# A change to a kernel

A Trainium2 kernel in Tile for eight cores. Each change is traced through the code before it is run; then its result is given, and at the end why.

## The inputs

From the reference program:

~~~python
D_MODEL = 1024
BATCH = 1
SEQ = 256
DEPTH = 2
N_MIXERS = 2
N_EVEN = (DEPTH + 1) // 2
N_ODD = DEPTH // 2
ALPHA = (2.0 * DEPTH) ** 0.25
BETA_INIT = (8.0 * DEPTH) ** -0.25
LN_EPS = 1e-5
GDN_K_HEADS = 4
GDN_V_HEADS = 8
GDN_HEAD_K = 128
GDN_HEAD_V = 128
GDN_KDIM = GDN_K_HEADS * GDN_HEAD_K
GDN_VDIM = GDN_V_HEADS * GDN_HEAD_V
GDN_CONV = 4
GDN_CHUNK = 64
GDN_QKV = 2 * GDN_KDIM + GDN_VDIM
GDN_IN = GDN_QKV + GDN_VDIM + 2 * GDN_V_HEADS
GDN_EPS = 1e-6
SWA_Q_HEADS = 16
SWA_KV_HEADS = 2
SWA_GROUP = SWA_Q_HEADS // SWA_KV_HEADS
SWA_HEAD_DIM = 64
SWA_WINDOW = 128
SWA_BLOCK = 128
SWA_QDIM = SWA_Q_HEADS * SWA_HEAD_DIM
SWA_KVDIM = SWA_KV_HEADS * SWA_HEAD_DIM
SWA_IN = SWA_QDIM + 2 * SWA_KVDIM
REL_BUCKETS = 32
REL_MAX_DIST = 128
FFN_DIM = 2816
N_EXPERTS = 8
TOP_K = 2
EXPERT_DIM = 3584
kernel_name = 'hybrid_gdn_swa_moe_deepnorm'
~~~

The reference program's inputs, by name, type and shape, before any split over the cores:

~~~text
x: bfloat16 [1, 256, 1024]
a_w_in: bfloat16 [1, 1024, 3088]
a_conv_w: bfloat16 [1, 4, 2048]
a_a_log: bfloat16 [1, 8]
a_dt_bias: bfloat16 [1, 8]
a_norm_w: bfloat16 [1, 128]
a_w_out: bfloat16 [1, 1024, 1024]
b_w_in: bfloat16 [1, 1024, 1280]
b_b_in: bfloat16 [1, 1280]
b_sinks: bfloat16 [1, 16]
b_w_out: bfloat16 [1, 1024, 1024]
rel_bias: bfloat16 [32, 16]
ffn_w_gate: bfloat16 [1, 1024, 2816]
ffn_w_up: bfloat16 [1, 1024, 2816]
ffn_w_down: bfloat16 [1, 2816, 1024]
moe_router: bfloat16 [1, 1024, 8]
moe_w_gate: bfloat16 [1, 8, 1024, 3584]
moe_w_up: bfloat16 [1, 8, 1024, 3584]
moe_w_down: bfloat16 [1, 8, 3584, 1024]
ln_g: bfloat16 [2, 2, 1024]
ln_b: bfloat16 [2, 2, 1024]
~~~

## The kernel

This version passes the check below. Parts that the changes do not touch are left out, as marked.

~~~python
import math
import numpy as np
import ml_dtypes
import concourse.bass as bass
from concourse import mybir
from concourse.dve_ops import TENSOR_MUL_SAT
BF = mybir.dt.bfloat16
F32 = mybir.dt.float32
I32 = mybir.dt.int32
AF = mybir.ActivationFunctionType
ALU = mybir.AluOpType
SYNC = mybir.DependencyInfo(mybir.DependencyClass.Sync, mybir.DependencyReason.DATA)
G8 = [list(range(8))]
A3 = ("core_a", "core_b", "hbm")
ALPHA = 4.0 ** 0.25
NEG = -1.0e30
FMAX = 3.3895313892515355e38
def input_shard_spec():
    return {
        "ffn_w_gate": (None, None, A3),
        "ffn_w_up": (None, None, A3),
        "ffn_w_down": (None, A3, None),
# ... lines 23 to 32 left out
def _consts():
# ... lines 34 to 45 left out
    for k in range(384):
        if 128 <= m[k] <= 255:
            d = dist[k]
            if d < 16:
                bkt = d
            else:
                bkt = 16 + int(np.float32(np.log(np.float32(d) / np.float32(16))) / np.float32(math.log(8)) * np.float32(16))
                bkt = min(bkt, 31)
            oh[bkt, k] = -1
        else:
            oh[32, k] = -NEG
    tri = (i[:, None] <= i[None, :]).astype(float)
    cmask = np.where(i[:, None] <= i[None, :], 0.0, NEG)
    bones = ((i[:, None] % 32) == (i[None, :] % 32)) / 1024.0
    iota = np.broadcast_to(np.arange(256), (128, 256))
    return {
        "A": (np.concatenate([ident, strict], 1), BF),
        "B": (np.concatenate([tri, cmask], 1), F32),
        "C": (offs, BF),
        "D": (bones, F32),
        "E": (np.concatenate([oh, iota], 1), BF),
    }
def kernel(tc, ins, outs):
    _body(tc, ins, outs)
def _body(tc, ins, outs):
    nc = tc.nc
    out = outs[0]
    V, S, T = nc.vector, nc.scalar, nc.tensor
    cn = _consts()
    def bcast(ap, dim, n):
        sh = list(ap.shape)
        return ap.unsqueeze(dim).to_broadcast(sh[:dim] + [n] + sh[dim:])
# ... lines 78 to 84 left out
    ):
        cnt = [0]
        def ps(dt=F32, free=None):
            cnt[0] += 1
            return pp.tile([128, free or (512 if dt == F32 else 1024)], dt, tag="ps", name=f"ps{cnt[0]}")
        def wslot(shape):
            cnt[0] += 1
            return wp.tile(shape, BF, tag="w", name=f"w{cnt[0]}")
        def big(shape=None):
            cnt[0] += 1
            return bp.tile(shape or [128, 8, 256], BF, tag="b", name=f"b{cnt[0]}")
        def const(name):
            arr, dt = cn[name]
            t = kp.tile([128, arr.shape[1]], dt, name="c_" + name)
            npd = ml_dtypes.bfloat16 if dt == BF else np.float32
            d = nc.inline_tensor(np.ascontiguousarray(arr.astype(npd)), name="k_" + name)
            nc.sync.dma_start(out=t[:], in_=d[:])
            return t
        wsrc = kp.tile([128, 512], BF, name="wsrc")
        V.memset(wsrc[:], 0.0)
        scr = kp.tile([128, 1], BF, name="scr")
        V.tensor_copy(out=scr[:], in_=wsrc[:, bass.ds(pidv, 1)])
# ... lines 107 to 110 left out
        wba = kp.tile([128, 8, 16], BF, name="wba")
        cwa = big([4, 2048])
        alog = kp.tile([128, 2], BF, name="alog")
# ... lines 114 to 126 left out
        cC = const("C")
        offs = cC[:].rearrange("p (l i) -> p l i", l=7)
        nc.sync.dma_start(out=win[:, :, 128:256], in_=w_in[:, :, bass.ds(128 * (pid // 2), 128)])
        nc.sync.dma_start(out=win[:, :, 384:512], in_=w_in[:, :, bass.ds(2048 + 128 * pid, 128)])
        normw = kp.tile([128, 128], BF, name="normw")
        nc.sync.dma_start(out=normw[:], in_=ins["a_norm_w"][0:1, :].to_broadcast([128, 128]))
        wo = kp.tile([128, 2, 1024], BF, name="wo")
        nc.sync.dma_start(out=wo[:, 0, :], in_=ins["a_w_out"][0])
        fg = wslot([128, 8, 352])
        fu = wslot([128, 8, 352])
        fd = wslot([128, 3, 1024])
        cD = const("D")
        bones = cD[:]
        xown = kp.tile([128, 256], BF, name="xown")
        lng = kp.tile([128, 4, 256], BF, name="lng")
        lnb = kp.tile([128, 4, 256], BF, name="lnb")
        lg = ins["ln_g"].rearrange("a b d -> (a b) d")
        lb = ins["ln_b"].rearrange("a b d -> (a b) d")
        nc.sync.dma_start(out=xown[:], in_=x[bass.ds(32 * pid, 32), :].rearrange("t (q f) -> q t f", q=4))
        for t, src in ((lng, lg), (lnb, lb)):
            for q in range(4):
                a = src[:, 256 * q:256 * q + 256]
                nc.sync.dma_start(out=t[32 * q:32 * q + 32], in_=a.unsqueeze(0).to_broadcast([32, 4, 256]))
        nc.sync.dma_start(out=fg[:], in_=ins["ffn_w_gate"][0].rearrange("(k p) f -> p k f", p=128))
        nc.sync.dma_start(out=fu[:], in_=ins["ffn_w_up"][0].rearrange("(k p) f -> p k f", p=128))
        fdw = ins["ffn_w_down"][0]
        nc.sync.dma_start(out=fd[:, 0:2, :], in_=fdw[0:256, :].rearrange("(k p) f -> p k f", p=128))
        nc.sync.dma_start(out=fd[0:96, 2, :], in_=fdw[256:352, :])
        bw = wslot([128, 8, 320])
        b_w_in = ins["b_w_in"][0].rearrange("(k p) f -> p k f", p=128)
        kv = pid // 4
        nc.sync.dma_start(out=bw[:, :, 0:128], in_=b_w_in[:, :, bass.ds(128 * pid, 128)])
        nc.sync.dma_start(out=bw[:, :, 128:192], in_=b_w_in[:, :, bass.ds(1024 + 64 * kv, 64)])
        nc.sync.dma_start(out=bw[:, :, 192:256], in_=b_w_in[:, :, bass.ds(1152 + 64 * kv, 64)])
        bb = ins["b_b_in"]
        bqk = kp.tile([128, 2], BF, name="bqk")
        nc.sync.dma_start(out=bqk[:, 0:1], in_=bb[0, bass.ds(128 * pid, 128)].rearrange("(p o) -> p o", o=1))
        nc.sync.dma_start(out=bqk[0:64, 1:2], in_=bb[0, bass.ds(1024 + 64 * kv, 64)].rearrange("(p o) -> p o", o=1))
        nc.sync.dma_start(out=bqk[64:128, 1:2], in_=bb[0, bass.ds(1152 + 64 * kv, 64)].rearrange("(p o) -> p o", o=1))
        nc.sync.dma_start(out=wo[:, 1, :], in_=ins["b_w_out"][0])
        sink = kp.tile([128, 2], BF, name="sink")
        cE = const("E")
        onehot, iota = cE[:, 0:384], cE[:, 384:640]
        nc.sync.dma_start(out=sink[:], in_=ins["b_sinks"][0:1, :].to_broadcast([128, 2]))
        rel = kp.tile([32, 2], BF, name="rel")
        nc.sync.dma_start(out=rel[:], in_=ins["rel_bias"][:, :])
        rout = kp.tile([128, 8, 8], BF, name="rout")
        nc.sync.dma_start(out=rout[:], in_=ins["moe_router"][0].rearrange("(k p) e -> p k e", p=128))
        mhalf = kp.tile([128, 2], F32, name="mhalf")
        V.memset(mhalf[:], -0.5)
        epsr = kp.tile([128, 2], F32, name="epsr")
        V.memset(epsr[:, 0:1], 0.0)
        V.memset(epsr[:, 1:2], 256.0 * 1e-5)
        wps = pw.tile([128, 512], F32, name="wps")
        def warm(n, cols=512):
            for _ in range(n):
                i = T.matmul(wps[:, 0:cols], lhsT=wsrc[:, 0:128], rhs=wsrc[:, 0:cols], start=True, stop=True)
                tc.keep_in_program_order(i)
        def preload(func):
            tc.keep_in_program_order(S.preload_act_table(func))
        def rsqrt(o, i):
            nc.gpsimd.tensor_tensor(out=o, in0=i, in1=mhalf[:, 0:i.shape[1]], op=ALU.pow)
        hm = kp.tile([128, 28, 256], BF, name="hm")
        queue = []
        def pump(n, after=None):
            for _ in range(min(n, len(queue))):
                get, sel, src = queue.pop(0)
                d = nc.sync.dma_start(out=sel(get()), in_=src)
                if after is not None:
                    tc.add_manual_dep(d.ins, after.ins.name, SYNC, reason="paced weight load")
        def lazy(shape, store):
            box = []
            def get():
                if not box:
                    box.append(wslot(shape))
                    store.append(box[0])
                return box[0]
            return get
        wgu, wds = [], []
        mine = [bass.ds(pid % 4 + 4 * e, 1) for e in range(2)]
        mg, mu = (ins[n][0].rearrange("e (k p) f -> p e k f", p=128) for n in ("moe_w_gate", "moe_w_up"))
        md = ins["moe_w_down"][0].rearrange("e (m p) f -> p e m f", p=128)
        for e in range(2):
            for ch in range(7):
                get = lazy([128, 2, 8, 256], wgu)
                queue.append((get, lambda t: t[:, 0].unsqueeze(1), mg[:, mine[e], :, 256 * ch:256 * ch + 256]))
                queue.append((get, lambda t: t[:, 1].unsqueeze(1), mu[:, mine[e], :, 256 * ch:256 * ch + 256]))
        for q in range(4):
            for e in range(2):
                queue.append((lazy([128, 14, 256], wds), lambda t: t[:].unsqueeze(1), md[:, mine[e], :, 256 * q:256 * q + 256]))
        def layer_norm_stage(y_ps, xres, li, last=False, warm_after=10, feed=0, meanwhile=None):
            mp = ps()
            T.matmul(mp[:, 0:2], lhsT=bones, rhs=epsr[:], start=True, stop=False)
            if not last:
                warm(3, 256)
            r = kp.tile([128, 256], F32, name=f"r{li}", tag="lnr")
            st = kp.tile([128, 2, 2], F32, name=f"st{li}")
            sq = kp.tile([128, 256], F32, name=f"sq{li}", tag="lnsq")
            for a in range(2):
                sl = slice(128 * a, 128 * a + 128)
                V.scalar_tensor_tensor(out=r[:, sl], in0=xres[:, sl], scalar=ALPHA, in1=y_ps[:, sl], op0=ALU.mult, op1=ALU.add, accum_out=st[:, a, 0:1])
                S.activation(out=sq[:, sl], in_=r[:, sl], func=AF.Square, accum_out=st[:, a, 1:2])
            for a in range(2):
                T.matmul(mp[:, 0:2], lhsT=bones, rhs=st[:, a, :], start=False, stop=(a == 1))
            if not last:
                warm(8, 256)
            ms = kp.tile([128, 4], F32, name=f"ms{li}")
            V.tensor_copy(out=ms[:, 0:1], in_=mp[:, 0:1])
            V.scalar_tensor_tensor(out=ms[:, 2:3], in0=ms[:, 0:1], scalar=ms[:, 0:1], in1=mp[:, 1:2], op0=ALU.mult, op1=ALU.subtract, reverse1=True)
            rsqrt(ms[:, 3:4], ms[:, 2:3])
            V.scalar_tensor_tensor(out=r[:], in0=r[:], scalar=ms[:, 0:1], in1=lng[:, li, :], op0=ALU.subtract, op1=ALU.mult)
            xb = kp.tile([128, 256], BF, name=f"xb{li}")
            V.scalar_tensor_tensor(out=xb[:], in0=r[:], scalar=ms[:, 3:4], in1=lnb[:, li, :], op0=ALU.mult, op1=ALU.add)
            if last:
                return xb, None, None
            xT = kp.tile([128, 2, 4, 32], BF, name=f"xT{li}")
            for a in range(2):
                tp = ps(BF)
                T.transpose(tp[:, 0:128], xb[:, 128 * a:128 * a + 128], ident)
                o_ = xT[:, a].rearrange("p q t -> p (q t)")
                if a == 0:
                    S.copy(out=o_, in_=tp[:, 0:128])
                else:
                    i = V.tensor_copy(out=o_, in_=tp[:, 0:128])
            pump(feed, i)
            if meanwhile:
                meanwhile()
            warm(warm_after)
            xf = kp.tile([128, 256], F32, name=f"xf{li}")
            V.scalar_tensor_tensor(out=xf[:], in0=r[:], scalar=ms[:, 3:4], in1=lnb[:, li, :], op0=ALU.mult, op1=ALU.add)
            return xb, xT, xf
        A2A = dict(rearrange="R P S F -> S P R F")
        AG = dict(repeat="R p f -> S p R f")
        def scatter_begin():
            return big([128, 2, 8, 128]), big([128, 2, 8, 128])
        def scatter_chunk(pair, partial, c):
            for h in range(2):
                for k in range(2):
                    dp = ps()
                    for j in range(2):
                        partial(dp[:, 128 * j:128 * j + 128], 2 * (2 * k + j) + h, slice(128 * c, 128 * c + 128))
                    o_ = pair[0][:, h, 4 * c:4 * c + 4].rearrange("p r (q t) -> p r q t", q=4)[:, :, 2 * k:2 * k + 2, :]
                    i_ = dp[:, 0:256].rearrange("p (q r t) -> p r q t", q=2, r=4)
                    i = V.tensor_copy(out=o_, in_=i_) if k == 0 else S.copy(out=o_, in_=i_)
            return i
        def scatter_sum(partial, byq=False, feed=0, warm_n=8, pair=None, last=None):
            send, recv = pair or scatter_begin()
            i = last
            for h in range(0 if pair else 2):
                for k in range(2):
                    dp = None if byq else ps()
                    for j in range(2):
                        i_ = ps()[:, 0:256] if byq else dp[:, 256 * j:256 * j + 256]
                        partial(i_, 4 * h + 2 * k + j if byq else 2 * (2 * k + j) + h)
                        if byq:
                            o_ = send[:, h].rearrange("p r (a q t) -> p r a q t", a=2, q=2)[:, :, j, k, :]
                            i_ = i_.rearrange("p (r t) -> p r t", r=8)
                            i = V.tensor_copy(out=o_, in_=i_) if j == 0 else S.copy(out=o_, in_=i_)
                    if not byq:
                        o_ = send[:, h].rearrange("p r (q t) -> p r q t", q=4)[:, :, 2 * k:2 * k + 2, :]
                        i_ = dp[:].rearrange("p (q r t) -> p r q t", q=2, r=8)
                        i = V.tensor_copy(out=o_, in_=i_) if k == 0 else S.copy(out=o_, in_=i_)
            pump(feed, i)
            warm(warm_n)
            with tc.collective(replica_groups=G8, shared_outs=[recv[:]], sems=2) as cc:
                incs = [cc.remote_dma_broadcast_einops(recv[:, a], send[:, a], remote_sem=cc.sems[a], **A2A) for a in range(2)]
                for a in range(2):
                    cc.wait_inc(cc.sems[a], incs[a], acquire=[recv[:, a]])
            y = ps()
            for h in range(2):
                if byq:
                    warm(1 if h else 3)
                for a in range(2 if byq else 1):
                    for s in range(8):
                        if byq:
                            T.matmul(y[64 * h:64 * h + 64, 128 * a:128 * a + 128], lhsT=recv[:, h, s, 64 * a:64 * a + 64], rhs=ident,
                                         start=(s == 0), stop=(s == 7), tile_position=(0, 64 * h))
                        else:
                            T.matmul(y[:, 128 * h:128 * h + 128], lhsT=recv[:, h, s, :], rhs=ident, start=(s == 0), stop=(s == 7))
            return y
        def gather_x(xT):
            recv = big([128, 2, 8, 128])
            with tc.collective(replica_groups=G8, shared_outs=[recv[:]], sems=2) as cc:
                incs = [cc.remote_dma_broadcast_einops(recv[:, a], xT[:, a].rearrange("p q t -> p (q t)"), remote_sem=cc.sems[a], **AG)
                        for a in range(2)]
                for a in range(2):
                    cc.wait_inc(cc.sems[a], incs[a], acquire=[recv[:, a]])
            return recv[:].rearrange("p a r (q t) -> p a r q t", q=4)
        pump(3)
        def proj_partial(rhs, i):
            return lambda o, d, t: T.matmul(o, lhsT=wo[:, i, 128 * d:128 * d + 128], rhs=rhs[:, t], start=True, stop=True)
        with tc.sbuf_pool(name="gdn", bufs=1) as gp:
            def gt(name, shape, dt=BF):
                return gp.tile(shape, dt, name="g_" + name)
# ... lines 321 to 327 left out
            for c in range(2):
                for hf in range(2):
# ... lines 330 to 334 left out
                    if hf == 0:
                        V.tensor_copy(out=o_, in_=i_)
                    else:
                        S.activation(out=o_, in_=i_, func=AF.Copy)
            bap = ps()
            for c in range(2):
# ... lines 341 to 347 left out
            sps = gt("sps", [128, 2], F32)
            tc.keep_in_program_order(S.activation(out=sps[:], in_=lv[:, :, 1], func=AF.Softplus, bias=adtf[:, 1:2]))
            preload(AF.Exp)
            nea = gt("nea", [128, 1], F32)
            tc.keep_in_program_order(S.activation(out=nea[:], in_=adtf[:, 0:1], func=AF.Exp))
            cw = gt("cw", [4, 3, 128])
            for s, e in enumerate((512 + 128 * (pidv // 2), 128 * (pidv // 2), 1024 + 128 * pidv)):
# ... lines 355 to 361 left out
            for j in (0, 1, 2, 3, 8, 9, 10, 11, 4, 5, 6, 7):
                (nc.gpsimd if j >= 4 else V).tensor_scalar(out=dg[:, j, :], in0=ident, scalar1=ccol[:, j:j + 1], scalar2=None, op0=ALU.mult)
            def proj(s):
                p = ps()
                for d in range(8):
                    T.matmul(p[:, 0:256], lhsT=win[:, d, 128 * s:128 * s + 128], rhs=xT[:, d, :], start=(d == 0), stop=(d == 7))
                return p
            def conv_silu2(s, p, name):
                if s == 0:
                    V.tensor_copy(out=cp[:, s, 3:259], in_=p[:, 0:256])
                else:
                    S.copy(out=cp[:, s, 3:259], in_=p[:, 0:256])
                y = ps()
                for j in range(4):
                    T.matmul(y[:, 0:256], lhsT=dg[:, 4 * s + j, :], rhs=cp[:, s, j:j + 256], start=(j == 0), stop=(j == 3))
                th = gt("th" + name, [128, 256])
                S.activation(out=th[:], in_=y[:, 0:256], func=AF.Tanh, scale=0.5)
                s2 = gt("s2" + name, [128, 256])
                V.scalar_tensor_tensor(out=s2[:], in0=th[:], scalar=1.0, in1=y[:, 0:256], op0=ALU.add, op1=ALU.mult)
                return s2
            def sumsq(s2, name):
                sq = gt("sq" + name, [128, 256])
                V.tensor_tensor(out=sq[:], in0=s2[:], in1=s2[:], op=ALU.mult)
                sp = ps()
                for c in range(2):
                    T.matmul(sp[:, c:c + 1], lhsT=sq[:, 128 * c:128 * c + 128], rhs=onec[:], start=True, stop=True)
                return sp
            warm(3)
# ... lines 390 to 404 left out
            dtmp = gt("dtmp", [128, 2, 128], F32)
            V.tensor_tensor(out=dtmp[:], in0=gr_ps[:, 0:256].rearrange("p (c i) -> p c i", c=2), in1=bcast(cmask, 1, 2), op=ALU.add)
            dec = gt("dec", [128, 2, 128])
            for c in range(2):
                S.activation(out=dec[:, c, :], in_=dtmp[:, c, :], func=AF.Exp, bias=gcs[:, 2 + c:3 + c])
            beta = gt("beta", [128, 2], F32)
            S.activation(out=beta[:], in_=lv[:, :, 0], func=AF.Tanh, scale=0.5)
            V.tensor_scalar(out=beta[:], in0=beta[:], scalar1=0.5, scalar2=0.5, op0=ALU.mult, op1=ALU.add)
            decs = gt("decs", [128, 2, 128])
            V.tensor_tensor(out=decs[:], in0=dec[:], in1=bcast(strict, 1, 2), op=ALU.mult)
            kk = ps()
            for c in range(2):
                sl = slice(128 * c, 128 * c + 128)
                T.matmul(kk[:, sl], lhsT=k2[:, sl], rhs=k2[:, sl], start=True, stop=True)
            ksp = sumsq(k2, "k")
            A1 = gt("A1", [128, 2, 128])
            V.tensor_tensor(out=A1[:], in0=kk[:, 0:256].rearrange("p (c i) -> p c i", c=2), in1=decs[:], op=ALU.mult)
            kn = gt("kn", [128, 2], F32)
            V.tensor_scalar(out=kn[:], in0=ksp[:, 0:2], scalar1=4e-6, scalar2=None, op0=ALU.add)
            rn2 = gt("rn2", [128, 2], F32)
            V.reciprocal(out=rn2[:], in_=kn[:])
            bk = gt("bk", [128, 2])
            V.tensor_tensor(out=bk[:], in0=rn2[:], in1=beta[:], op=ALU.mult)
            rnk = gt("rnk", [128, 2], F32)
            rsqrt(rnk[:], kn[:])
            rb = gt("rb", [128, 2], F32)
            nc.gpsimd.tensor_tensor(out=rb[:], in0=rnk[:], in1=beta[:], op=ALU.mult)
            br_ps = ps()
            for c in range(2):
                T.matmul(br_ps[:, 128 * c:128 * c + 128], lhsT=bk[:, c:c + 1].to_broadcast([128, 128]), rhs=ident, start=True, stop=True)
            v2 = conv_silu2(2, vP, "v")
            AT = gt("AT", [128, 2, 128])
            V.tensor_tensor(out=AT[:], in0=A1[:], in1=br_ps[:, 0:256].rearrange("p (c i) -> p c i", c=2), op=ALU.mult)
            ATm = gt("ATm", [128, 2, 7, 128])
            T2 = gt("T2", [128, 2, 2, 128])
            tc.keep_in_program_order(V.tensor_tensor(out=ATm[:, :, 0, :], in0=AT[:], in1=bcast(offs[:, 0, :], 1, 2), op=ALU.mult))
            tc.keep_in_program_order(V.tensor_tensor(out=T2[:, :, 1, :], in0=bcast(ident, 1, 2), in1=ATm[:, :, 0, :], op=ALU.subtract))
            V.tensor_tensor(out=ATm[:, :, 1, :], in0=AT[:], in1=bcast(offs[:, 1, :], 1, 2), op=ALU.mult)
            qP = proj(1)
# ... lines 444 to 448 left out
            for l in range(3, 7):
                nc.gpsimd.tensor_tensor(out=ATm[:, :, l, :], in0=AT[:], in1=bcast(offs[:, l, :], 1, 2), op=ALU.mult)
            M1 = gt("M1", [128, 2, 128])
            side = {}
            def side_q():
                side["q2"] = conv_silu2(1, qP, "q")
            def side_t():
# ... lines 456 to 464 left out
                egr = gt("egr", [128, 128])
                S.activation(out=egr[:], in_=gr_ps[:, 128:256], func=AF.Exp)
                kd0 = gt("kd0", [128, 2], F32)
                S.activation(out=kd0[:, 0:1], in_=gcs[:, 0:1], func=AF.Exp, scale=-1.0, bias=gl0[:, 0:1])
                S.activation(out=kd0[:, 1:2], in_=gcs[:, 1:2], func=AF.Exp)
                nb = gt("nb", [128, 1], F32)
                V.tensor_scalar(out=nb[:], in0=rn2[:, 1:2], scalar1=beta[:, 1:2], scalar2=-1.0, op0=ALU.mult, op1=ALU.mult)
# ... lines 472 to 476 left out
            def side_qk():
                q2 = side["q2"]
                qsp = sumsq(q2, "q")
                qe = gt("qe", [128, 2], F32)
                V.tensor_scalar(out=qe[:], in0=qsp[:, 0:2], scalar1=1.28e-4, scalar2=5.12e-10, op0=ALU.mult, op1=ALU.add)
                qk = ps()
                for c in range(2):
                    sl = slice(128 * c, 128 * c + 128)
                    T.matmul(qk[:, sl], lhsT=k2[:, sl], rhs=q2[:, sl], start=True, stop=True)
                AQ = gt("AQ", [128, 2, 128])
                V.tensor_tensor(out=AQ[:], in0=qk[:, 0:256].rearrange("p (c i) -> p c i", c=2), in1=dec[:], op=ALU.mult)
# ... lines 488 to 492 left out
            def part_z(n):
                for c, d in zmm[:n]:
                    T.matmul(zp[:, 128 * c:128 * c + 128], lhsT=xT[:, d, 128 * c:128 * c + 128], rhs=win[:, d, 384:512], start=(d == 0), stop=(d == 7))
                del zmm[:n]
            def side_z():
                thz = gt("thz", [128, 256])
                S.activation(out=thz[:], in_=zp[:, 0:256], func=AF.Tanh, scale=0.5)
                zs = gt("zs", [128, 2, 128], F32)
                V.scalar_tensor_tensor(out=zs[:].rearrange("p c i -> p (c i)"), in0=thz[:], scalar=1.0, in1=zp[:, 0:256], op0=ALU.add, op1=ALU.mult)
                V.scalar_tensor_tensor(out=zs[:], in0=zs[:], scalar=0.5, in1=bcast(normw[:], 1, 2), op0=ALU.mult, op1=ALU.mult)
                side["zs"] = zs
            sides = [None, side_q, side_t, side_qk, None, side_z, None]
            for l in range(1, 7):
                m1p = []
                for c in range(2):
                    mp = ps()
                    T.matmul(mp[:, 0:128], lhsT=ATm[:, c, l, :], rhs=T2[:, c, 0, :], start=True, stop=True)
                    m1p.append(mp)
                part_z(4)
                xps = []
                for c in range(2):
                    if c == 0:
                        S.activation(out=M1[:, c, :], in_=m1p[c][:, 0:128], func=AF.Copy, scale=-1.0)
                    else:
                        V.tensor_scalar(out=M1[:, c, :], in0=m1p[c][:, 0:128], scalar1=-1.0, scalar2=None, op0=ALU.mult)
                    xp = ps()
                    if l < 6:
                        T.matmul(xp[:, 0:128], lhsT=T2[:, c, 1, :], rhs=ident, start=True, stop=False)
                        T.matmul(xp[:, 0:128], lhsT=T2[:, c, 1, :], rhs=M1[:, c, :], start=False, stop=True)
                    T.matmul(xp[:, 128:256], lhsT=T2[:, c, 0, :], rhs=ident, start=True, stop=False)
                    T.matmul(xp[:, 128:256], lhsT=M1[:, c, :], rhs=T2[:, c, 1, :], start=False, stop=True)
                    xps.append(xp)
                lo = 0 if l < 6 else 1
                V.tensor_copy(out=T2[:, 0, lo:2, :], in_=xps[0][:, 128 * lo:256].rearrange("p (n i) -> p n i", i=128))
                S.copy(out=T2[:, 1, lo:2, :], in_=xps[1][:, 128 * lo:256].rearrange("p (n i) -> p n i", i=128))
# ... lines 528 to 542 left out
            vnp = ps()
            T.matmul(vnp[:, 0:128], lhsT=T2[:, 1, 1, :], rhs=vb[:, 1, :], start=True, stop=False)
            T.matmul(vnp[:, 0:128], lhsT=nwt[:], rhs=s1[:], start=False, stop=True)
            vn = gt("vn", [128, 128])
            V.tensor_copy(out=vn[:], in_=vnp[:, 0:128])
            oP = ps()
            T.matmul(oP[:, 0:128], lhsT=AQ[:, 0, :], rhs=u0[:], start=True, stop=True)
            oQ = ps()
            T.matmul(oQ[:, 0:128], lhsT=qd[:], rhs=s1[:], start=True, stop=False)
            T.matmul(oQ[:, 0:128], lhsT=AQ[:, 1, :], rhs=vn[:], start=False, stop=True)
            osq = gt("osq", [128, 2, 128])
            oss = gt("oss", [128, 2], F32)
            og = gt("og", [128, 2, 128])
            otp = ps(BF)
            osend = kp.tile([128, 256], BF, name="osend")
            ov = osend
            pair1 = scatter_begin()
            for c, op_ in ((0, oP), (1, oQ)):
                S.activation(out=osq[:, c, :], in_=op_[:, 0:128], func=AF.Square, accum_out=oss[:, c:c + 1])
                V.scalar_tensor_tensor(out=oss[:, c:c + 1], in0=oss[:, c:c + 1], scalar=1.0 / 128, in1=qe[:, c:c + 1], op0=ALU.mult, op1=ALU.add)
                rsqrt(oss[:, c:c + 1], oss[:, c:c + 1])
                V.scalar_tensor_tensor(out=og[:, c, :], in0=op_[:, 0:128], scalar=oss[:, c:c + 1], in1=zs[:, c, :], op0=ALU.mult, op1=ALU.mult)
                T.transpose(otp[:, 128 * c:128 * c + 128], og[:, c, :], ident)
                V.tensor_copy(out=ov[:, 128 * c:128 * c + 128], in_=otp[:, 128 * c:128 * c + 128])
                last = scatter_chunk(pair1, proj_partial(osend, 0), c)
        dscr = nc.dram_tensor("bias_scratch", [2, 128 * 384], BF)
        bt = kp.tile([128, 2, 256], BF, name="bt")
        relr = kp.tile([33, 2, 128], BF, name="relr")
        ext = kp.tile([128, 2, 384], BF, name="ext")
        def bias_tile():
            V.memset(relr[:], 1.0)
            V.tensor_copy(out=relr[0:32], in_=bcast(rel[:], 2, 128))
            for h in range(2):
                ep = ps()
                T.matmul(ep[:, 0:384], lhsT=relr[:, h, :], rhs=onehot[0:33, :], start=True, stop=True)
                V.tensor_copy(out=ext[:, h, :], in_=ep[:, 0:384])
                nc.sync.dma_start(out=dscr[h].rearrange("(p f) -> p f", p=128), in_=ext[:, h, :])
            for h in range(2):
                nc.sync.dma_start(out=bt[:, h, :], in_=dscr[h, 127:127 + 383 * 128].rearrange("(p f) -> p f", f=383)[:, 0:256])
# ... lines 582 to 585 left out
        hT = kp.tile([128, 3, 256], BF, name="hT")
        sg = kp.tile([128, 3, 256], BF, name="sg")
        gps = [[ps(), ps()] for _ in range(3)]
        for a in range(2):
            for m in range(3):
                w = 128 if m < 2 else 96
                for half, wt in ((0, fg), (1, fu)):
                    for q in range(4):
                        T.matmul(gps[m][half][0:w, 0:256], lhsT=wt[:, 2 * q + a, 128 * m:128 * m + w], rhs=xa[:, a, :, q, :],
                                     start=(a == 0 and q == 0), stop=(a == 1 and q == 3))
        for m in range(3):
            w = 128 if m < 2 else 96
            S.activation(out=sg[0:w, m, :], in_=gps[m][0][0:w, 0:256], func=AF.Silu)
            V.tensor_tensor(out=hT[0:w, m, :], in0=sg[0:w, m, :], in1=gps[m][1][0:w, 0:256], op=ALU.mult)
        preload(AF.Exp)
        def ffn_partial(o, d):
            for m in range(3):
                w = 128 if m < 2 else 96
                T.matmul(o, lhsT=fd[0:w, m, 128 * d:128 * d + 128], rhs=hT[0:w, m, :], start=(m == 0), stop=(m == 2))
        y2 = scatter_sum(ffn_partial, feed=3)
        xb2, xT2, xf2 = layer_norm_stage(y2[:, 0:256], xf1[:], 1, feed=6)
        xa2 = gather_x(xT2)
        bqf = kp.tile([128, 2], F32, name="bqf")
        V.tensor_copy(out=bqf[:], in_=bqk[:])
        sinkf = kp.tile([128, 2], F32, name="sinkf")
        V.tensor_scalar(out=sinkf[:], in0=sink[:], scalar1=-1.0, scalar2=None, op0=ALU.mult)
        with tc.sbuf_pool(name="swa", bufs=1) as sp:
            def st_(name, shape, dt=BF):
                return sp.tile(shape, dt, name="s_" + name)
# ... lines 615 to 621 left out
            vT = st_("vT", [128, 256])
            S.activation(out=kT[0:64, :], in_=kp_[0:64, 0:256], func=AF.Identity, bias=bqf[0:64, 1:2])
            V.tensor_scalar(out=kT[64:128, :], in0=kp_[0:64, 0:256], scalar1=bqf[0:64, 1:2], scalar2=None, op0=ALU.add)
            S.activation(out=vT[64:128, :], in_=kp_[64:128, 0:256], func=AF.Identity, bias=bqf[64:128, 1:2])
            qT = st_("qT", [128, 256])
            V.tensor_scalar(out=qT[:], in0=qp[:, 0:256], scalar1=bqf[:, 0:1], scalar2=-0.125, op0=ALU.add, op1=ALU.mult)
            vp = ps(BF)
            for b in range(2):
# ... lines 630 to 632 left out
            asend = kp.tile([128, 256], BF, name="asend")
            nm = st_("nm", [128, 4], F32)
            den = st_("den", [128, 4], F32)
            grp = [(b, h, slice(64 * h, 64 * h + 64), 128 + 128 * b) for b in (1, 0) for h in range(2)]
            scs, s1s, pbs, pts = [], [], [], []
            for b, h, hs, nk in grp:
# ... lines 639 to 642 left out
            for i, (b, h, hs, nk) in enumerate(grp):
                s1_ = st_(f"s1{i}", [128, 257], F32)
                V.tensor_copy(out=s1_[:, nk:nk + 1], in_=sinkf[:, h:h + 1])
                V.tensor_tensor_reduce(out=s1_[:, 0:nk], in0=scs[i][:, 0:nk], in1=bt[:, h, 256 - nk:256], scale=1.0, scalar=sinkf[:, h:h + 1],
                                       op0=ALU.add, op1=ALU.min, accum_out=nm[:, i:i + 1])
                p_ = st_(f"p{i}", [128, 257], F32)
                S.activation(out=p_[:, 0:nk + 1], in_=s1_[:, 0:nk + 1], func=AF.Exp, scale=-1.0, bias=nm[:, i:i + 1], accum_out=den[:, i:i + 1])
                s1s.append(p_)
            for i, (b, h, hs, nk) in enumerate(grp):
# ... lines 652 to 666 left out
        pp_ = proj_partial(asend, 1)
        y3 = scatter_sum(lambda o, d: pp_(o, d, slice(0, 256)), feed=2)
        xb3, xT3, xf3 = layer_norm_stage(y3[:, 0:256], xf2[:], 2, warm_after=0)
        with tc.sbuf_pool(name="moe", bufs=1) as mp_:
            def mt(name, shape, dt=BF):
                return mp_.tile(shape, dt, name="m_" + name)
# ... lines 673 to 682 left out
            ee = mt("ee", [32, 9], F32)
            S.activation(out=ee[:, 0:8], in_=lo, func=AF.Exp, bias=nv1[:, 0:1])
            gates = mt("gates", [32, 8], F32)
            V.scalar_tensor_tensor(out=gates[:], in0=lo, scalar=top[:, 1:2], in1=ee[:, 0:8], op0=ALU.is_ge, op1=ALU.mult, accum_out=ee[:, 8:9])
            V.reciprocal(out=ee[:, 8:9], in_=ee[:, 8:9])
            V.tensor_scalar(out=gates[:], in0=gates[:], scalar1=ee[:, 8:9], scalar2=None, op0=ALU.mult)
# ... lines 689 to 692 left out
            with tc.collective(replica_groups=G8, shared_outs=[gal[:], xal[:]], sems=2) as cc:
# ... lines 694 to 700 left out
                cc.wait_inc(r1, n1, acquire=[xal[:]])
            ge = mt("ge", [128, 2, 2], F32)
            i = V.tensor_copy(out=ge[:].unsqueeze(3), in_=gal[:].rearrange("p j (e f) -> p j e f", e=2)[:, :, :, bass.ds(pidv % 4, 1)])
            pump(4, i)
            mkb = mt("mkb", [128, 2, 2])
            V.tensor_scalar(out=mkb[:], in0=ge[:], scalar1=0.0, scalar2=None, op0=ALU.is_gt)
            pps = ps()
            T.matmul(pps[:, 4:6], lhsT=onesb[:], rhs=mkb[:, 0, :], start=True, stop=False)
            T.matmul(pps[:, 4:6], lhsT=onesb[:], rhs=mkb[:, 1, :], start=False, stop=True)
            T.matmul(pps[:, 0:4], lhsT=strict, rhs=mkb[:].rearrange("p j e -> p (j e)"), start=True, stop=False)
            T.matmul(pps[:, 2:4], lhsT=onesb[:], rhs=mkb[:, 0, :], start=False, stop=True)
            ni = mt("ni", [128, 4], I32)
            V.tensor_scalar(out=ni[:, 0:2], in0=pps[:, 4:6], scalar1=1.0, scalar2=None, op0=ALU.max)
            pos = mt("pos", [128, 2, 2], F32)
            V.tensor_copy(out=pos[:].rearrange("p j e -> p (j e)"), in_=pps[:, 0:4])
            mk = mt("mk", [128, 2, 2], F32)
            V.tensor_copy(out=mk[:], in_=mkb[:])
            Pm = mt("Pm", [128, 2, 2, 256])
            Pg = mt("Pg", [128, 2, 2, 256])
            def select(e):
                for j in range(2):
                    tc.keep_in_program_order(V.tensor_scalar(out=Pm[:, e, j, :], in0=iota, scalar1=pos[:, j, e:e + 1], scalar2=mk[:, j, e:e + 1],
                                                             op0=ALU.is_equal, op1=ALU.mult))
            select(0)
            cf = mt("cf", [1, 5], F32)
            G = nc.gpsimd
            G.tensor_copy(out=cf[:, 0:2], in_=ni[0:1, 0:2])
            G.tensor_scalar(out=cf[:, 0:2], in0=cf[:, 0:2], scalar1=128.0, scalar2=None, op0=ALU.is_gt)
            G.tensor_tensor(out=cf[:, 2:3], in0=cf[:, 0:1], in1=cf[:, 1:2], op=ALU.add)
            for k, w in ((3, 127.0), (4, 255.0)):
                G.tensor_scalar(out=cf[:, k:k + 1], in0=cf[:, 2:3], scalar1=1.0, scalar2=w, op0=ALU.min, op1=ALU.mult)
            tc.keep_in_program_order(G.tensor_scalar(out=ni[0:1, 2:4], in0=cf[:, 3:5], scalar1=1.0, scalar2=None, op0=ALU.add))
            sr = {}
            def load_widths(eng, lo, hi):
                li, w = nc.values_load_multi_w_load_instructions(ni[0:1, lo:hi], engines=[eng.engine])
                for i in li:
                    tc.keep_in_program_order(i)
                regs = [eng.shape_register(i) for i in range(lo, hi)]
                eng.move_shape(regs, [[(1, x)] for x in w])
                for i, r in zip(range(lo, hi), regs):
                    sr[eng, i] = r
            def dyn(eng, ap, i):
                return ap.shape_from_register(sr[eng, i])
            for eng in (T, S, V):
                load_widths(eng, 0, 1)
            xs = [big(), big()]
            def gather(e):
                for d in range(8):
                    gp2 = ps()
                    for j in range(2):
                        T.matmul(dyn(T, gp2[:, 0:256], e), lhsT=xal[:, j, 128 * d:128 * d + 128], rhs=dyn(T, Pm[:, e, j, :], e),
                                 start=(j == 0), stop=(j == 1))
                    if d % 2 == 0:
                        tc.keep_in_program_order(V.tensor_copy(out=dyn(V, xs[e][:, d, :], e), in_=dyn(V, gp2[:, 0:256], e)))
                    else:
                        tc.keep_in_program_order(S.activation(out=dyn(S, xs[e][:, d, :], e), in_=dyn(S, gp2[:, 0:256], e), func=AF.Copy))
            yT4 = [mt(f"yT{i}", [128, 2, 256]) for i in range(4)]
            yb4 = [mt(f"yb{i}", [128, 2, 256]) for i in range(4)]
            for t in yT4 + yb4:
                tc.keep_in_program_order(nc.gpsimd.memset(t[:], 0.0))
            pgt = mt("pgt", [128, 2, 2, 256])
            def combine_matrix(e):
                for j in range(2):
                    tc.keep_in_program_order(V.tensor_scalar(out=Pg[:, e, j, :], in0=iota, scalar1=pos[:, j, e:e + 1], scalar2=ge[:, j, e:e + 1],
                                                             op0=ALU.is_equal, op1=ALU.mult))
                for s in range(2):
                    tp = ps(BF)
                    for j in range(2):
                        T.transpose(tp[:, 128 * j:128 * j + 128], Pg[:, e, j, 128 * s:128 * s + 128], ident)
                    V.tensor_copy(out=pgt[:, e, s, :].rearrange("p (n j) -> p n j", j=2), in_=tp[:, 0:256].rearrange("p (j n) -> p n j", j=2))
            sgs = [mt(f"sgm{i}", [128, 256]) for i in range(3)]
            gather(0)
            select(1)
            for eng in (T, S, V):
                load_widths(eng, 1, 4)
            while len(queue) > 8:
                pump(1)
            for ch in range(14):
                e = ch // 7
                w = wgu[ch]
                for mm in range(2):
                    m = 2 * ch + mm
                    hp = ps()
                    for half in range(2):
                        for d in range(8):
                            T.matmul(dyn(T, hp[:, 256 * half:256 * half + 256], e), lhsT=w[:, half, d, 128 * mm:128 * mm + 128],
                                     rhs=dyn(T, xs[e][:, d, :], e), start=(d == 0), stop=(d == 7))
                    sgm = sgs[m % 3]
                    S.activation(out=dyn(S, sgm[:], e), in_=dyn(S, hp[:, 0:256], e), func=AF.Silu)
                    V.custom_op(TENSOR_MUL_SAT, out=dyn(V, hm[:, m, :], e), in0=dyn(V, sgm[:], e), in1=dyn(V, hp[:, 256:512], e), s0=FMAX, s1=-FMAX)
                pump(1)
                if ch == 1:
                    gather(1)
                if ch in (3, 5):
                    combine_matrix(ch // 2 - 1)
            def down(i):
                e, yt = i % 2, yT4[i % 4]
                for a in range(2):
                    p = ps()
                    for m in range(14):
                        T.matmul(dyn(T, p[:, 0:256], e), lhsT=wds[i][:, m, 128 * a:128 * a + 128], rhs=dyn(T, hm[:, 14 * e + m, :], e),
                                 start=(m == 0), stop=(m == 13))
                    if a == 0:
                        V.tensor_copy(out=dyn(V, yt[:, a, :], e), in_=dyn(V, p[:, 0:256], e))
                    else:
                        S.activation(out=dyn(S, yt[:, a, :], e), in_=dyn(S, p[:, 0:256], e), func=AF.Copy)
            def turn(i):
                e, yt, yb = i % 2, yT4[i % 4], yb4[i % 4]
                for a in range(2):
                    p = ps()
                    T.matmul(p[:, 0:128], lhsT=yt[:, a, 0:128], rhs=ident, start=True, stop=True)
                    T.matmul(dyn(T, p[:, 128:256], 2), lhsT=yt[:, a, 128:256], rhs=dyn(T, ident, 2), start=True, stop=True)
                    sl = slice(128 * a, 128 * a + 128)
                    if a == 0:
                        V.tensor_copy(out=yb[:, 0, sl], in_=p[:, 0:128])
                        V.tensor_copy(out=dyn(V, yb[:, 1, sl], 2), in_=dyn(V, p[:, 128:256], 2))
                    else:
                        S.copy(out=yb[:, 0, sl], in_=p[:, 0:128])
                        S.activation(out=dyn(S, yb[:, 1, sl], 2), in_=dyn(S, p[:, 128:256], 2), func=AF.Copy)
            order = [("D", 0), ("D", 1), ("T", 0)]
            for q in range(3):
                order += [("D", 2 * q + 2), ("T", 2 * q + 1), ("D", 2 * q + 3), ("T", 2 * q + 2), ("C", q)]
            order += [("T", 7), ("C", 3)]
            def moe_partial(o, d):
                q, a = d // 2, d % 2
                while a == 0:
                    k, i = order.pop(0)
                    if k == "C":
                        break
                    (down if k == "D" else turn)(i)
                for e in range(2):
                    for s_ in range(2):
# ... lines 833 to 844 left out
        for q in range(4):
            (nc.sync if q % 2 == 0 else nc.scalar).dma_start(out=ov[q], in_=fin[32 * q:32 * q + 32])
~~~

## The check

Each version is built for the chip and then run in the instruction-level simulator with its race detector on. The run must end, and the outputs must be finite and agree with the reference within bounds. A version can fail by a data race, a semaphore race, a deadlock, NaN or inf, wrong values, a read of memory that it has not written, or a refusal by the build. The simulator fills memory that was never written with NaN and refuses most reads of bytes that still belong to an earlier tile. Tile gives a tile its slot at its first write; tiles of one tag take their slots in the order in which the code first writes them, while other ready work may be reordered; a deadlock over slots is found when the kernel is built.

## Change 1, to the kernel above

~~~diff
--- before.py
+++ after.py
@@ -225,21 +225,28 @@
             for a in range(2):
                 sl = slice(128 * a, 128 * a + 128)
                 V.scalar_tensor_tensor(out=r[:, sl], in0=xres[:, sl], scalar=ALPHA, in1=y_ps[:, sl], op0=ALU.mult, op1=ALU.add, accum_out=st[:, a, 0:1])
-                S.activation(out=sq[:, sl], in_=r[:, sl], func=AF.Square, accum_out=st[:, a, 1:2])
+                if a == 0:
+                    S.activation(out=sq[:, sl], in_=r[:, sl], func=AF.Square, accum_out=st[:, a, 1:2])
+                else:
+                    V.scalar_tensor_tensor(out=sq[:, sl], in0=r[:, sl], scalar=1.0, in1=r[:, sl], op0=ALU.mult, op1=ALU.mult, accum_out=st[:, a, 1:2])
             for a in range(2):
                 T.matmul(mp[:, 0:2], lhsT=bones, rhs=st[:, a, :], start=False, stop=(a == 1))
             if not last:
                 warm(8, 256)
             ms = kp.tile([128, 4], F32, name=f"ms{li}")
+            tc.keep_in_program_order(V.scalar_tensor_tensor(out=ms[:, 2:3], in0=mp[:, 0:1], scalar=mp[:, 0:1], in1=mp[:, 1:2],
+                                                            op0=ALU.mult, op1=ALU.subtract, reverse1=True))
+            rsqrt(ms[:, 3:4], ms[:, 2:3])
             V.tensor_copy(out=ms[:, 0:1], in_=mp[:, 0:1])
-            V.scalar_tensor_tensor(out=ms[:, 2:3], in0=ms[:, 0:1], scalar=ms[:, 0:1], in1=mp[:, 1:2], op0=ALU.mult, op1=ALU.subtract, reverse1=True)
-            rsqrt(ms[:, 3:4], ms[:, 2:3])
             V.scalar_tensor_tensor(out=r[:], in0=r[:], scalar=ms[:, 0:1], in1=lng[:, li, :], op0=ALU.subtract, op1=ALU.mult)
             xb = kp.tile([128, 256], BF, name=f"xb{li}")
-            V.scalar_tensor_tensor(out=xb[:], in0=r[:], scalar=ms[:, 3:4], in1=lnb[:, li, :], op0=ALU.mult, op1=ALU.add)
             if last:
+                V.scalar_tensor_tensor(out=xb[:], in0=r[:], scalar=ms[:, 3:4], in1=lnb[:, li, :], op0=ALU.mult, op1=ALU.add)
                 return xb, None, None
             xT = kp.tile([128, 2, 4, 32], BF, name=f"xT{li}")
+            for a in range(2):
+                sl = slice(128 * a, 128 * a + 128)
+                V.scalar_tensor_tensor(out=xb[:, sl], in0=r[:, sl], scalar=ms[:, 3:4], in1=lnb[:, li, sl], op0=ALU.mult, op1=ALU.add)
             for a in range(2):
                 tp = ps(BF)
                 T.transpose(tp[:, 0:128], xb[:, 128 * a:128 * a + 128], ident)
@@ -248,6 +255,7 @@
                     S.copy(out=o_, in_=tp[:, 0:128])
                 else:
                     i = V.tensor_copy(out=o_, in_=tp[:, 0:128])
+                    tc.keep_in_program_order(i)
             pump(feed, i)
             if meanwhile:
                 meanwhile()
@@ -760,9 +768,6 @@
                 tc.keep_in_program_order(nc.gpsimd.memset(t[:], 0.0))
             pgt = mt("pgt", [128, 2, 2, 256])
             def combine_matrix(e):
-                for j in range(2):
-                    tc.keep_in_program_order(V.tensor_scalar(out=Pg[:, e, j, :], in0=iota, scalar1=pos[:, j, e:e + 1], scalar2=ge[:, j, e:e + 1],
-                                                             op0=ALU.is_equal, op1=ALU.mult))
                 for s in range(2):
                     tp = ps(BF)
                     for j in range(2):
@@ -771,6 +776,10 @@
             sgs = [mt(f"sgm{i}", [128, 256]) for i in range(3)]
             gather(0)
             select(1)
+            for e in range(2):
+                for j in range(2):
+                    tc.keep_in_program_order(V.tensor_scalar(out=Pg[:, e, j, :], in0=iota, scalar1=pos[:, j, e:e + 1], scalar2=ge[:, j, e:e + 1],
+                                                             op0=ALU.is_equal, op1=ALU.mult))
             for eng in (T, S, V):
                 load_widths(eng, 1, 4)
             while len(queue) > 8:
~~~

### Trace

1. The hunks in order.
- Hunk 1a: in `layer_norm_stage`, the sum of squares of half `a == 1` moves from ScalarE to a VectorE `scalar_tensor_tensor` writing `sq[:, 128:256]` and `st[:, 1, 1:2]`.
- Hunk 1b: the variance instruction now precedes the copy of the mean. It reads `mp[:, 0:1]` as `in0`, `mp[:, 0:1]` as `scalar` and `mp[:, 1:2]` as `in1`, and is kept in program order. `rsqrt` follows it, then the copy to `ms[:, 0:1]`.
- Hunk 1c: `xb` is written in two halves unless `last`.
- Hunk 2: the VectorE copy to `xT` half 1 is kept in program order.
- Hunks 3 and 4: the four `Pg` writes leave `combine_matrix` and go after `select(1)`, for both experts.
No tile shape, pool tag, `bufs` count or semaphore changes.

2. Hunk 1a, the arithmetic. The new instruction computes (r · 1.0) · r with `accum_out`. Does the accumulator add when `op1` is a multiply? The gate code has `op0=ALU.is_ge, op1=ALU.mult, accum_out=ee[:, 8:9]` and then takes the reciprocal of that as the normaliser of the gates, so there the accumulator is a sum. `st[:, 1, 1:2]` therefore gets the same kind of sum as the ScalarE Square gave.

3. Hunk 1a, coverage and order. For a=0, `st[:, 0, 0:1]` comes from VectorE and `st[:, 0, 1:2]` from ScalarE. For a=1, VectorE writes both columns of `st[:, 1, :]`. All four columns are written before the two matmuls read them. `r[:, 128:256]` is written by the preceding VectorE instruction and read by the new one. The Trainium skill warns that the pipeline drain alone does not make a same-engine read after write safe; here Tile records the dependency and generates the semaphore, and no critical section encloses it. Both inputs are the same SBUF tensor and start at partition 0, so the different-quadrant hazard is absent.

4. Does the later in-place write of `r` now overtake a read? `V.scalar_tensor_tensor(out=r[:], in0=r[:], scalar=ms[:, 0:1], ...)` needs `ms[:, 0:1]`, which comes from `mp`, whose last matmuls read `st`. Both squares have thus read `r` by then, and Tile tracks the write after read as well.

5. Hunk 1b, contents of `mp`. The group on columns 0:2 opens with `rhs=epsr[:]`, `start=True`, and receives a=0 and then a=1, with `stop` at a=1. So `mp[:, 0:1]` holds the mean and `mp[:, 1:2]` the mean square plus epsilon. The warm matmuls write `wps`, another tile. The intended value is mp1 − mp0², as `reverse1=True` gave before. All bytes read are written, and the read waits for the last matmul.

6. Hunk 1b, operand legality. The old line had `in0=ms[:, 0:1], scalar=ms[:, 0:1], in1=mp[:, 1:2]`: one tensor input from PSUM. The new line has `in0=mp[:, 0:1], scalar=mp[:, 0:1], in1=mp[:, 1:2]`. Is it saved by one of them being a scalar? The Trainium skill, on its PSUM page, allows a VectorE instruction at most one tensor input from PSUM and excludes pointer scalars from the count. Removing `scalar` from the count leaves `in0` and `in1`, both tensors and both from PSUM tile `mp`. Width does not help: a `[128, 1]` access pattern passed as `in0` or `in1` is still a tensor input. The excepted pairs, a match-value load with find-index or match-replace, do not include this instruction.

7. What follows from the illegal form? It is emitted on every call, the `last` one included, so no schedule avoids it. On the chip the second input reads as zeros with no error. The variance would then be 0 − mean², which is not positive, and `rsqrt` is a `pow` with −0.5: a negative base gives NaN and a zero base gives inf. A builder that enforces operand rules refuses the instruction before that. Printed VectorE instructions whose operands are visible, such as `A1` (`kk` with `decs`), `hT` (`sg` with `gps`) and the TENSOR_MUL_SAT call (`sgm` with `hp`), each pair one PSUM input with one SBUF input, so none of these exercises the form.

8. The rest of hunk 1b. `ms[:, 2:3]` is written before `rsqrt` reads it on GpSimd, which touches only SBUF (`ms`, `mhalf`). `ms[:, 0:1]` is written by the copy before the `r` update reads it. `mp` is released after that copy, now its last reader.

9. Hunk 1c. For a=0, `xb[:, 0:128]` uses `lnb[:, li, 0:128]`; for a=1, columns 128:256. Together they cover 256 columns before the transposes and the returned `xb`. With `last`, the full-width write remains and nothing is left unwritten.

10. Hunk 2. The kept copy needs the transpose of half 1, which needs `xb` half 1, written earlier in program order. Could the kept chain form a cycle? The kept variance instruction comes earlier, the kept warm matmuls before it do not depend on it, and `warm(warm_after)` comes later in the code. Every dependency points backwards, so no cycle appears. `pump(feed, i)` still names this copy.

11. Hunks 3 and 4. `Pg[:, e, j, :]` reads `iota`, `pos` and `ge`, all written before `select(0)`. Trips (0,0), (0,1), (1,0), (1,1) cover the tile. Readers are the transposes in `combine_matrix(0)` at ch=3 (3//2−1=0) and `combine_matrix(1)` at ch=5 (5//2−1=1), both later. `Pg` is one full tile, so early writing reuses no slot, and these writes need no weight or PSUM slot. Each has only SBUF operands, with two F32 pointer scalars as in `select`.

12. Weighing. The reductions, split writes and moved `Pg` lines hold. One fault remains: two PSUM tensor inputs in the variance instruction, met unconditionally. A refusal at build comes first; if the build let it through and zeros were read, NaN or inf would follow; a simulator that ignores the limit would give correct numbers. The forecast is refusal of the operand form.

Verdict before the run: the build refuses it (chance of passing: 24 in 100).

### Result

The version was refused by the build.

~~~text
ValueError: I-697: both tensor inputs of this Vector instruction are in PSUM, and the engine takes the second as zeros. Copy one of them to SBUF first
I-697 was traced at kernel.py:279
~~~

## Trying a fix

Step 6 found this: in the variance instruction `in0=mp[:, 0:1]` and `in1=mp[:, 1:2]` are the two PSUM tensor inputs that I-697 names. Line 279 is likely this line in the built file's own numbering. The mean must reach `ms[:, 0:1]` first and be `in0`.

~~~diff
--- before.py
+++ after.py
@@ -235,8 +235,8 @@
                 warm(8, 256)
             ms = kp.tile([128, 4], F32, name=f"ms{li}")
-            tc.keep_in_program_order(V.scalar_tensor_tensor(out=ms[:, 2:3], in0=mp[:, 0:1], scalar=mp[:, 0:1], in1=mp[:, 1:2],
+            V.tensor_copy(out=ms[:, 0:1], in_=mp[:, 0:1])
+            tc.keep_in_program_order(V.scalar_tensor_tensor(out=ms[:, 2:3], in0=ms[:, 0:1], scalar=ms[:, 0:1], in1=mp[:, 1:2],
                                                             op0=ALU.mult, op1=ALU.subtract, reverse1=True))
             rsqrt(ms[:, 3:4], ms[:, 2:3])
-            V.tensor_copy(out=ms[:, 0:1], in_=mp[:, 0:1])
             V.scalar_tensor_tensor(out=r[:], in0=r[:], scalar=ms[:, 0:1], in1=lng[:, li, :], op0=ALU.subtract, op1=ALU.mult)
             xb = kp.tile([128, 256], BF, name=f"xb{li}")
~~~

The variance instruction now has one PSUM tensor input, `mp[:, 1:2]`, with the operands of the passing kernel, and the copy of the mean precedes it. No tile is added. The other hunks stay: the VectorE square, the split `xb`, the kept copies and the early `Pg` writes. The refusal may have hidden a slot deadlock through the kept order, but the kept instructions depend only on earlier code, so passing is likely. Chance of passing: 88 in 100.

The patched version passed the check.

The run confirms that one PSUM tensor input in the variance instruction is accepted and that the outputs agree with the reference; the patched version was not run on a chip. The patch cures the fault but gives up the part of hunk 1b that put the variance before the copy of the mean; keeping the variance in program order remains. The other hunks passed together, none tested alone. The sentence that the mean must reach `ms[:, 0:1]` first and be `in0` asks more than the rule does: the message asks for either input to be copied to SBUF, so a copy of `mp[:, 1:2]` would also meet it; that form was not run.

## Why change 1 failed

The rule that decides the case is the one in the message and on the Trainium skill's PSUM page: a VectorE instruction takes at most one tensor input from PSUM, and a second is read as zeros. The build therefore stops, and no program exists.

Before the change, the copy of the mean came first, so `in0` and `scalar` lay in SBUF and only `in1` in PSUM.

The trace in hindsight. The forecast was right for the right cause. Step 6 decided it: it set `scalar` aside and still counted `in0` and `in1`. Step 7's "A builder that enforces operand rules refuses the instruction" left open whether this builder checks the rule, since no printed line showed it; the message settles it. Step 12's alternative of a simulator that ignores the limit never arose. The trace named no second fault. The doubts it closed, in steps 2 to 4 and 9 to 11, concern the accumulated square, the split `xb`, the kept copy and the moved `Pg` writes; the patched version leaves those forms standing, and it passed the check.

To carry over. When a change feeds a VectorE instruction from PSUM, for example by dropping a PSUM-to-SBUF copy or moving it later, count its tensor inputs in PSUM: at most one is allowed, and neither a pointer scalar nor an input of the excepted pairs that step 6 names counts.
